# A change to a kernel

A Trainium2 kernel in Tile. Each change is traced through the code before it is run; then its result is given, and at the end why.

## The inputs

From the reference program:

~~~python
D_MODEL = 2048
BATCH = 1
SEQ = 256
DEPTH = 1
D_MIX = D_MODEL
CONV_W = D_MIX // 2
CONV_GROUPS = 16
GLA_HEADS = 4
GLA_DV = D_MIX - CONV_W
HEAD_V = GLA_DV // GLA_HEADS
GLA_DK = GLA_DV // 2
HEAD_K = GLA_DK // GLA_HEADS
GATE_RANK = 16
GATE_TAU = 16
CHUNK = 64
CONV_K = 3
D_FF = 5632
EPS = 1e-6
D_IN = 3 * CONV_W + 2 * GLA_DK + 2 * GLA_DV + GATE_RANK
kernel_name = "hybrid_conv_gla_convffn_adaln"
_drawn_inputs = setup_inputs
def setup_inputs(seed: int = 0) -> dict:
    key = jax.random.key(seed)
    ks = jax.random.split(key, 20)
    n = jax.random.normal
    f = jnp.float32
    L = DEPTH
    return {
        "x": n(ks[0], (BATCH, SEQ, D_MODEL), f),
        "c": n(ks[1], (BATCH, D_MODEL), f),
        "w_mod": n(ks[2], (L, D_MODEL, 6 * D_MODEL), f) * (0.5 * D_MODEL ** -0.5),
        "b_mod": 0.01 * n(ks[3], (L, 6 * D_MODEL), f),
        "mix_pre_w": 1.0 + 0.05 * n(ks[4], (L, D_MODEL), f),
        "mix_post_w": 1.0 + 0.05 * n(ks[5], (L, D_MODEL), f),
        "w_in": n(ks[6], (L, D_MODEL, D_IN), f) * D_MODEL ** -0.5,
        "conv_w": n(ks[7], (L, CONV_K, CONV_W), f) * CONV_K ** -0.5,
        "gate_w2": n(ks[8], (L, GATE_RANK, GLA_DK), f) * GATE_RANK ** -0.5,
        "gate_b": 0.01 * n(ks[9], (L, GLA_DK), f),
        "gla_norm_w": 1.0 + 0.05 * n(ks[10], (L, HEAD_V), f),
        "w_out": n(ks[11], (L, D_MIX, D_MODEL), f) * D_MIX ** -0.5,
        "ffn_pre_w": 1.0 + 0.05 * n(ks[12], (L, D_MODEL), f),
        "ffn_post_w": 1.0 + 0.05 * n(ks[13], (L, D_MODEL), f),
        "w_up": n(ks[14], (L, D_MODEL, 2 * D_FF), f) * D_MODEL ** -0.5,
        "ffn_conv_w": n(ks[15], (L, CONV_K, 2 * D_FF), f) * CONV_K ** -0.5,
        "w_down": n(ks[16], (L, D_FF, D_MODEL), f) * D_FF ** -0.5,
    }
def setup_inputs(seed=0):
    import zlib
    import numpy as np
    out = dict(_drawn_inputs(seed))
    spreads = {}
    factors = {'b_mod': 3.431,
     'mix_post_w': 3.486,
     'gate_b': 8.0,
     'gla_norm_w': 7.809,
     'ffn_pre_w': 2.985,
     'ffn_post_w': 3.92}
    for name, (base, spread) in spreads.items():
        noise = np.random.default_rng([zlib.crc32(name.encode()), seed]).standard_normal(out[name].shape)
        drawn = base * np.exp(spread * noise) if base else spread * noise
        out[name] = __import__('jax').numpy.asarray(drawn.astype(out[name].dtype))
    for name, factor in factors.items():
        out[name] = (out[name] * factor).astype(out[name].dtype)
    return out
~~~

## The kernel

This version passes the check below.

~~~python
from contextlib import ExitStack
import concourse.bass as bass
from concourse import mybir
from concourse._compat import with_exitstack
F32 = mybir.dt.float32
F32R = mybir.dt.float32r
BF16 = mybir.dt.bfloat16
U8 = mybir.dt.uint8
AF = mybir.ActivationFunctionType
ALU = mybir.AluOpType
AX = mybir.AxisListType
P = 128
D = 2048
T = 256
KT = D // P
DFF = 5632
EPS = 1e-6
NMIX = 48
HEADS = 4
TAU = 16.0
QS = 128.0 ** -0.5
CHUNKS = (2, 4, 5, 5)
NMASK = 6
NBIG = 26
GEND = -3
FULL = (6, 10, 14)
NRAW = 4
NHI = 3
NLO = 2
NHF = 3
class Unit:
    def __init__(self, prep, low, mm, fin=()):
        self.prep, self.low, self.mm, self.fin = prep, low, mm, fin
        self.early, self.pre, self.mid, self.late = [], [], [], []
def spread(steps, units):
    places = [p for u in units for p in (u.early, u.mid)]
    for i, f in enumerate(steps):
        places[i * len(places) // len(steps)].append(f)
def drive(units):
    due = {}
    n = len(units)
    units[0].prep()
    units[0].low()
    units[1].prep()
    for i, u in enumerate(units):
        for f in u.early:
            f()
        if i + 2 < n:
            units[i + 2].prep()
        if i + 1 < n:
            units[i + 1].low()
        for f in u.pre:
            f()
        u.mm()
        for f in u.mid:
            f()
        for f in due.pop(i, ()):
            f()
        for f in u.late:
            f()
        for lag, f in enumerate(u.fin):
            due.setdefault(i + 1 + lag, []).append(f)
    for i in sorted(due):
        for f in due[i]:
            f()
@with_exitstack
def layer_kernel(ctx: ExitStack, tc, x, c, w_mod, b_mod, mix_pre_w, mix_post_w, w_in, conv_w, gate_w2, gate_b,
                 gla_norm_w, w_out, ffn_pre_w, ffn_post_w, w_up, ffn_conv_w, w_down, ident_in, masks_in, out):
    nc = tc.nc
    x, out = x[0], out[0]
    w_mod, w_in, w_out, w_up, w_down = w_mod[0], w_in[0], w_out[0], w_up[0], w_down[0]
    const = ctx.enter_context(tc.tile_pool(name="const", bufs=1))
    small = ctx.enter_context(tc.tile_pool(name="small", bufs=1))
    big = ctx.enter_context(tc.tile_pool(name="big", bufs=NBIG))
    wts = ctx.enter_context(tc.tile_pool(name="wts", bufs=2))
    psp = ctx.enter_context(tc.tile_pool(name="psp", bufs=8, space=bass.MemoryType.PSUM))
    uid = [0]
    def nm(s):
        uid[0] += 1
        return f"{s}_{uid[0]}"
    def slot(shape, dt=F32):
        return big.tile(shape, dt, tag="big", name=nm("big"))
    def bank(shape):
        return psp.tile(shape, F32, tag="ps", name=nm("ps"))
    def col(n, name, dt=F32):
        return const.tile([P, n], dt, tag=name, name=name)
    def raw_tile(shape):
        return wts.tile(shape, F32, tag="raw", name=nm("raw"), bufs=NRAW)
    def stt(o, a, s, b, op0=ALU.mult, op1=ALU.add):
        nc.vector.scalar_tensor_tensor(o, a, s, b, op0=op0, op1=op1)
    def high(raw, shape):
        hi = wts.tile(shape, F32R, tag="wh", name=nm("wh"), bufs=NHI)
        nc.scalar.copy(hi, raw)
        return hi
    def low(raw, hi, shape):
        lo = wts.tile(shape, F32R, tag="wl", name=nm("wl"), bufs=NLO)
        nc.vector.tensor_sub(lo, raw, hi.bitcast(F32))
        return lo
    c_sb = col(KT, "c_sb")
    nc.scalar.dma_start(c_sb, c.rearrange("b (p j) -> p (b j)", j=KT))
    c_act = col(KT, "c_act")
    nc.scalar.activation(c_act, c_sb, AF.Silu)
    ident = col(P, "ident")
    nc.scalar.dma_start(ident, ident_in)
    ones = col(P, "ones")
    nc.gpsimd.memset(ones, 1.0)
    eps_t = col(1, "eps_t")
    nc.gpsimd.memset(eps_t, EPS)
    xs = [[slot([P, 1024]) for _ in range(2)] for _ in range(2)]
    NSV = 58
    sv_r = const.tile([NSV, P], F32, tag="sv_r", name="sv_r")
    sv = col(NSV, "sv")
    def small_columns():
        ps = bank([P, NSV])
        nc.tensor.transpose(ps, sv_r, ident[:NSV, :NSV])
        nc.vector.tensor_copy(sv, ps)
    pre_c, fpre_c = sv[:, 0:16], sv[:, 16:32]
    def conv_c(k, o):
        return sv[:, 32 + k * 8 + o:33 + k * 8 + o]
    fcw = const.tile([P, 3, 88], F32, tag="fcw", name="fcw")
    def load_fcw():
        fr = slot([88, 3, P])
        nc.gpsimd.dma_start(fr, ffn_conv_w.rearrange("l k (o p) -> (l o) k p", p=P))
        ps = bank([P, 3, 88])
        for k in range(3):
            nc.tensor.transpose(ps[:, k, :], fr[:, k, :], ident[:88, :88])
        nc.scalar.copy(fcw, ps)
    gla = {}
    alr_w = const.tile([P, KT, 16], F32, tag="alr_w", name="alr_w")
    def load_small():
        nc.gpsimd.dma_start(sv_r[0:16, :], mix_pre_w.rearrange("l (o p) -> (l o) p", p=P))
        nc.gpsimd.dma_start(sv_r[16:32, :], ffn_pre_w.rearrange("l (o p) -> (l o) p", p=P))
        nc.gpsimd.dma_start(sv_r[32:56, :], conv_w.rearrange("l k (o p) -> (l k o) p", p=P))
        nc.gpsimd.dma_start(sv_r[56:58, :], gla_norm_w.rearrange("l (o p) -> (l o) p", p=P))
        nc.gpsimd.dma_start(alr_w, w_in[:, 6144:6160].rearrange("(k p) n -> p k n", p=P))
    def load_gate():
        gw = gla["w"] = slot([17, 512])
        nc.gpsimd.dma_start(gw[0:16, :], gate_w2[0])
        nc.gpsimd.dma_start(gw[16:17, :], gate_b)
    def load_x(t):
        for h in range(2):
            nc.sync.dma_start(xs[t][h], x[t * P:(t + 1) * P, h * 1024:(h + 1) * 1024])
    masks = const.tile([P, NMASK, P], U8, tag="masks", name="masks")
    def load_masks():
        masks_f = slot([P, NMASK, P])
        nc.gpsimd.dma_start(masks_f, masks_in)
        nc.vector.tensor_copy(masks, masks_f)
    reset = col(T, "reset")
    nc.gpsimd.memset(reset, 1.0)
    for i in range(4):
        nc.gpsimd.memset(reset[:, i * 64:i * 64 + 1], 0.0)
    w_mod_v = w_mod.rearrange("(p j) (s n) -> p j s n", j=KT, s=6)
    b_mod_v = b_mod.rearrange("l (s n) -> l s n", s=6)
    def mod_steps(s0, n, a, w, nj):
        accs, steps, cur = [], [], {}
        def step(j):
            if j == 0:
                if n * w <= 1024:
                    acc = slot([P, n, w])
                else:
                    acc = wts.tile([P, n, w], F32, tag="macc", name=nm("macc"), bufs=2)
                nc.gpsimd.memset(acc, 0.0)
                nc.gpsimd.dma_start(acc[0:1, :, :], b_mod_v[:, s0:s0 + n, a:a + w])
                cur["acc"] = acc
                accs.extend(acc[:, s, :] for s in range(n))
            if j % nj == 0:
                cur["r"] = raw_tile([P, nj, n, w])
                if nj == 1:
                    nc.sync.dma_start(cur["r"][:, 0, :, :], w_mod_v[:, j, s0:s0 + n, a:a + w])
                else:
                    for s in range(n):
                        nc.sync.dma_start(cur["r"][:, :, s, :], w_mod_v[:, j:j + nj, s0 + s, a:a + w])
            stt(cur["acc"], cur["r"][:, j % nj, :, :], c_act[:, j:j + 1], cur["acc"])
        return accs, [lambda j=j: step(j) for j in range(KT)]
    def mod_columns(accs, n, pre, tagname):
        ash = const.tile([P, 2 * n], F32, tag=tagname, name=nm("ash"))
        pss = []
        def products():
            for s in range(2):
                for i in range(n):
                    if i % 4 == 0:
                        pss.append((s, i, min(4, n - i), bank([P, 4, P])))
                    nc.tensor.matmul(pss[-1][3][:, i % 4, :], accs[s][:, i * P:(i + 1) * P], ones,
                                     start=True, stop=True)
        def columns():
            for s, i, m, ps in pss:
                d = ash[:, s * n + i:s * n + i + m]
                if s == 0:
                    nc.vector.tensor_copy(d, ps[:, :m, 0])
                else:
                    stt(d, ps[:, :m, 0], 1.0, pre[:, i:i + m], ALU.add, ALU.mult)
        return ash, products, columns
    def mod_rows(accs, post):
        res = []
        for h in range(2):
            g = slot([P, 1024])
            nc.gpsimd.dma_start(g, post[:, h * 1024:(h + 1) * 1024].rearrange("a n -> (a n)").partition_broadcast(P))
            for q in range(2):
                ps = bank([P, 512])
                s = slice(q * 512, (q + 1) * 512)
                nc.tensor.matmul(ps, ones, accs[0][:, h * 1024 + q * 512:h * 1024 + (q + 1) * 512],
                                 start=True, stop=True)
                nc.vector.tensor_mul(g[:, s], ps, g[:, s])
            res.append(g)
        return res
    def rstd_of(ss, n, name):
        s1 = small.tile([P, 1], F32, tag=name + "s", name=nm(name))
        nc.vector.tensor_reduce(s1, ss[:, :n], AX.X, ALU.add)
        r = small.tile([P, 1], F32, tag=name + "r", name=nm(name))
        nc.scalar.activation(r, s1, AF.Sqrt, bias=eps_t, scale=1.0 / D)
        nc.vector.reciprocal(r, r)
        return r
    def warm_sqrt():
        w = small.tile([P, 1], F32, tag="warm", name=nm("warm"))
        nc.scalar.activation(w, eps_t, AF.Sqrt)
    def square_sum(src, dst):
        jk = wts.tile([P, 512], BF16, tag="junk", name=nm("junk"), bufs=1)
        nc.scalar.activation(jk[:, :src.shape[-1]], src, AF.Square, accum_out=dst)
    def norm_diag(t, name):
        ss = small.tile([P, 4], F32, tag=name + "ss", name=nm(name))
        for h in range(4):
            square_sum(xs[t][h // 2][:, (h % 2) * 512:(h % 2 + 1) * 512], ss[:, h:h + 1])
        r = rstd_of(ss, 4, name)
        dg = small.tile([P, P], F32, tag=f"diag{t}", name=nm(name))
        nc.vector.tensor_scalar_mul(dg, ident, r)
        return dg
    def turn_norm(diags, kts):
        ps = bank([P, 2, T])
        for i, k in enumerate(kts):
            for t in range(2):
                nc.tensor.matmul(ps[:, i, t * P:(t + 1) * P],
                                 xs[t][k // 8][:, (k % 8) * P:(k % 8 + 1) * P], diags[t], start=True, stop=True)
        return ps
    def modulate(ps, kts, ash, n, base, hf):
        for i, k in enumerate(kts):
            b = k - base
            nc.scalar.activation(hf[:, i, :], ps[:, i, :], AF.Identity,
                                 bias=ash[:, b:b + 1], scale=ash[:, n + b:n + b + 1])
    def act_high(kts, hf, hts):
        j, i0, m = kts[0] // 2, kts[0] % 2, len(kts)
        if j not in hts:
            hts[j] = slot([P, 2, 2, T], F32R)
        d, src = hts[j][:, i0:i0 + m, :, :], hf[:, :m, :]
        nc.scalar.copy(d[:, :, 0, :], src)
        return d, src
    def act_low(d, src):
        nc.vector.tensor_sub(d[:, :, 1, :], src, d[:, :, 0, :].bitcast(F32))
    def hf_tile():
        return wts.tile([P, 2, T], F32, tag="hf", name=nm("hf"), bufs=NHF)
    def act_split(dst, src):
        nc.scalar.copy(dst[:, :, 0, :], src)
        nc.vector.tensor_sub(dst[:, :, 1, :], src, dst[:, :, 0, :].bitcast(F32))
    def pairs(a, b):
        res = []
        while a < b:
            e = min(b, a - a % 2 + 2)
            res.append(tuple(range(a, e)))
            a = e
        return res
    bounds = [0]
    for n in CHUNKS:
        bounds.append(bounds[-1] + n)
    names = ("cb0", "cb1", "cc0", "cc1", "cx0", "cx1", "q", "k", "v0", "v1", "r0", "r1")
    proj = {}
    alr = const.tile([17, T], F32, tag="alr", name="alr")
    nc.gpsimd.memset(alr, 1.0)
    hts, h32 = {}, {}
    hf0 = slot([P, CHUNKS[0], T])
    def evac(ci, pair, ps):
        name = names[pair // 2]
        if name not in proj:
            proj[name] = slot([P, 4, T])
        dst = proj[name][:, (pair % 2) * 2:(pair % 2) * 2 + 2, :]
        if ci == 0:
            nc.scalar.activation(dst, ps, AF.Copy, scale=QS if name == "q" else 1.0)
        elif name == "q":
            stt(dst, ps, QS, dst)
        else:
            nc.vector.tensor_add(dst, dst, ps)
    def modulate_chunk(ci, ash):
        k0, k1 = bounds[ci], bounds[ci + 1]
        kept = []
        def first():
            for kts in pairs(k0, k1):
                ps = turn_norm(dg1, kts)
                hf = hf0 if ci == 0 else hf_tile()
                modulate(ps, kts, ash, CHUNKS[ci], k0, hf)
                for i, k in enumerate(kts):
                    h32.setdefault(ci, {})[k] = hf[:, i, :]
                kept.append((kts, hf, act_high(kts, hf, hts) if ci else None))
        def second():
            ps = bank([P, T])
            for kts, hf, parts in kept:
                for i, k in enumerate(kts):
                    nc.tensor.matmul(ps[:16, :], alr_w[:, k, :], hf[:, i, :], start=(k == k0), stop=(k == k1 - 1))
                if parts:
                    act_low(*parts)
            if ci == 0:
                nc.vector.tensor_copy(alr[:16, :], ps[:16, :])
            else:
                nc.vector.tensor_add(alr[:16, :], alr[:16, :], ps[:16, :])
        return first, second
    def in_units(ci):
        k0, n = bounds[ci], CHUNKS[ci]
        if n <= 4:
            groups = [tuple(range(g, g + 4)) for g in list(range(24, 48, 4)) + list(range(0, 24, 4))]
        else:
            groups = [tuple(range(g, g + 3)) for g in (24, 27, 30, 33)] + [(36, 37), (38, 39)]
            for o, m in ((0, 3), (3, 3), (6, 2)):
                groups += [tuple(range(g + o, g + o + m)) for g in (8, 16, 0)]
            groups += [(40, 41, 42), (43, 44, 45), (46, 47)]
        banks = {}
        def unit(tiles, plain):
            m = len(tiles)
            cur = {}
            def prep():
                r = raw_tile([P, n, m * P])
                nc.sync.dma_start(r, w_in[k0 * P:(k0 + n) * P, tiles[0] * P:(tiles[-1] + 1) * P]
                                  .rearrange("(k p) n -> p k n", p=P))
                cur["w"] = (r,) if plain else (high(r, [P, n, m * P]),)
                cur["r"] = r
            def lows():
                if not plain:
                    cur["w"] += (low(cur["r"], cur["w"][0], [P, n, m * P]),)
            def mm():
                w = cur["w"]
                for o, nt in enumerate(tiles):
                    if nt // 2 not in banks:
                        banks[nt // 2] = bank([P, 2, T])
                    ps = banks[nt // 2][:, nt % 2, :]
                    cs = slice(o * P, (o + 1) * P)
                    for kk in range(n):
                        k = k0 + kk
                        st, sp = kk == 0, kk == n - 1
                        if plain:
                            nc.tensor.matmul(ps, w[0][:, kk, cs], h32[ci][k], start=st, stop=sp)
                        else:
                            ht = hts[k // 2]
                            nc.tensor.matmul(ps, w[0][:, kk, cs], ht[:, k % 2, 0, :], start=st, stop=False)
                            nc.tensor.matmul(ps, w[0][:, kk, cs], ht[:, k % 2, 1, :], start=False, stop=False)
                            nc.tensor.matmul(ps, w[1][:, kk, cs], ht[:, k % 2, 0, :], start=False, stop=sp)
            def fin():
                for nt in tiles:
                    if nt % 2 == 1:
                        evac(ci, nt // 2, banks[nt // 2])
            return Unit(prep, lows, mm, [fin])
        return [unit(g, ci == 0 or (ci == len(CHUNKS) - 1 and i in FULL)) for i, g in enumerate(groups)]
    mts = {}
    def conv_pair(i):
        s = slice((i % 2) * 2, (i % 2) * 2 + 2)
        def first():
            cb, cc, cx = (proj[n + str(i // 2)][:, s, :] for n in ("cb", "cc", "cx"))
            nc.vector.tensor_mul(cc, cc, cx)
            for j in range(2):
                nc.scalar.activation(cx[:, j, :], cc[:, j, :], AF.Copy, scale=conv_c(2, 2 * i + j))
            for tap, d in ((1, 1), (0, 2)):
                for j in range(2):
                    stt(cx[:, j, d:], cc[:, j, :T - d], conv_c(tap, 2 * i + j), cx[:, j, d:])
            nc.vector.tensor_mul(cb, cb, cx)
            mts[i] = slot([P, 2, 2, T], F32R)
            nc.scalar.copy(mts[i][:, :, 0, :], cb)
        def second():
            cb = proj["cb" + str(i // 2)][:, s, :]
            nc.vector.tensor_sub(mts[i][:, :, 1, :], cb, mts[i][:, :, 0, :].bitcast(F32))
        return first, second
    flat = lambda a: a.rearrange("p h t -> p (h t)")
    halves = lambda a, w: flat(a).rearrange("p (n a w) -> p n a w", a=2, w=w)
    def gla_gate0():
        b = gla["b"] = slot([P, HEADS, T])
        gla["qk"] = [(slot([P, HEADS, T]), slot([P, HEADS, T])) for _ in range(2)]
        qb, kb = gla["qk"][0]
        pss = []
        for hh in range(2):
            ps = bank([P, 2, T])
            for i in range(2):
                h = hh * 2 + i
                nc.tensor.matmul(ps[:, i, :], gla["w"][:, h * P:(h + 1) * P], alr, start=True, stop=True)
            pss.append(ps)
        gla["z"] = pss
    def gla_gate1():
        qb, kb = gla["qk"][0]
        for hh, ps in enumerate(gla["z"]):
            nc.scalar.activation(qb[:, hh * 2:hh * 2 + 2, :], ps, AF.Abs)
        nc.scalar.activation(kb, qb, AF.Exp, scale=-1.0)
        nc.scalar.activation(qb, kb, AF.Ln, bias=ones[:, 0:1])
    def gla_gate2():
        b, (qb, kb) = gla["b"], gla["qk"][0]
        for hh, ps in enumerate(gla["z"]):
            hs = slice(hh * 2, hh * 2 + 2)
            stt(kb[:, hs, :], ps, 0.0, qb[:, hs, :], ALU.min, ALU.subtract)
        for h in range(HEADS):
            nc.vector.tensor_tensor_scan(b[:, h, :], reset, kb[:, h, :], 0.0, ALU.mult, ALU.add)
        q2, k2 = gla["qk"][1]
        nc.gpsimd.memset(q2, 0.0)
        nc.gpsimd.memset(k2, 0.0)
    def gla_v(t):
        v = gla.setdefault("v", {})
        v[t] = slot([P, 1024])
        for g in range(2):
            ps = bank([P, 4, P])
            for i in range(4):
                nc.tensor.transpose(ps[:, i, :], proj[f"v{g}"][:, i, t * P:(t + 1) * P], ident)
            nc.scalar.copy(v[t][:, g * 512:(g + 1) * 512], ps)
    def gla_s():
        sa = slot([P, 2, HEADS, P])
        gla["s"] = [sa[:, 0, :, :], slot([P, HEADS, P]), sa[:, 1, :, :]]
        nc.gpsimd.memset(sa, 0.0)
    def gla_scores(kb, qb, jt, it):
        ps = bank([P, HEADS, P])
        for h in range(HEADS):
            nc.tensor.matmul(ps[:, h, :], kb[:, h, jt * P:(jt + 1) * P], qb[:, h, it * P:(it + 1) * P],
                             start=True, stop=True)
        return ps
    def mask_of(i):
        return masks[:, i:i + 1, :].to_broadcast([P, HEADS, P])
    def gla_level(lv):
        w = 1 << max(lv, 0)
        pss = []
        def tensors():
            return (gla["b"], *gla["qk"][lv % 2], proj["q"], proj["k"])
        def diff():
            b, qb, kb, q, k = tensors()
            if lv == 0:
                return
            if lv < 6:
                v3 = lambda a: flat(a).rearrange("p (n m) -> p n m", m=2 * w)
                r = halves(b, w)[:, :, 0, w - 1:w].to_broadcast([P, 512 // w, 2 * w])
                nc.vector.tensor_sub(v3(qb), v3(b), r)
            elif lv == 6:
                bl, kl = halves(b, w), halves(kb, w)
                r = bl[:, :, 0, w - 1:w].to_broadcast([P, 8, w])
                nc.vector.tensor_sub(kl[:, :, 0, :], bl[:, :, 0, :], r)
            else:
                r0, r1, r2 = (b[:, :, i:i + 1].to_broadcast([P, HEADS, 64]) for i in (63, 127, 191))
                nc.vector.tensor_sub(kb[:, :, 64:128], b[:, :, 64:128], r1)
                nc.vector.tensor_sub(kb[:, :, 0:64], b[:, :, 0:64], r0)
                nc.vector.tensor_sub(kb[:, :, 0:64], kb[:, :, 0:64], r1)
                nc.vector.tensor_add(qb[:, :, 192:256], b[:, :, 192:256], r2)
        def decay():
            b, qb, kb, q, k = tensors()
            if lv == 0:
                r = halves(b, 1)
                nc.vector.tensor_sub(halves(qb, 1)[:, :, 1, :], r[:, :, 1, :], r[:, :, 0, :])
                nc.scalar.activation(halves(qb, 1)[:, :, 1, :], halves(qb, 1)[:, :, 1, :], AF.Exp, scale=1.0 / TAU)
            elif lv < 6:
                nc.scalar.activation(halves(kb, w)[:, :, 0, :], halves(qb, w)[:, :, 0, :], AF.Exp, scale=-1.0 / TAU)
                nc.scalar.activation(halves(qb, w)[:, :, 1, :], halves(qb, w)[:, :, 1, :], AF.Exp, scale=1.0 / TAU)
            elif lv == 6:
                kl = halves(kb, w)[:, :, 0, :]
                nc.scalar.activation(kl, kl, AF.Exp, scale=-1.0 / TAU)
                nc.scalar.activation(halves(qb, w)[:, :, 1, :], halves(b, w)[:, :, 1, :], AF.Exp, scale=1.0 / TAU)
            else:
                nc.scalar.activation(kb[:, :, 0:128], kb[:, :, 0:128], AF.Exp, scale=-1.0 / TAU)
                nc.scalar.activation(qb[:, :, 128:192], b[:, :, 128:192], AF.Exp, scale=1.0 / TAU)
                nc.scalar.activation(qb[:, :, 192:256], qb[:, :, 192:256], AF.Exp, scale=1.0 / TAU)
        def mult():
            b, qb, kb, q, k = tensors()
            for o, a, i in ((kb, k, 0), (qb, q, 1)):
                if lv == 0 and i == 0:
                    continue
                d = halves(o, w)[:, :, i, :]
                nc.vector.tensor_mul(d, d, halves(a, w)[:, :, i, :])
        def products():
            b, qb, kb, q, k = tensors()
            if lv == -1:
                pss.extend(gla_scores(k, q, t, t) for t in range(2))
            elif lv == 7:
                pss.append(gla_scores(kb, qb, 0, 1))
            else:
                pss.extend(gla_scores(k if lv == 0 else kb, qb, t, t) for t in range(2))
        def put():
            s = gla["s"]
            if lv == 7:
                nc.scalar.copy(s[1], pss[0])
                return
            for t, ps in enumerate(pss):
                if lv >= 4:
                    for j0 in range(0, P, 2 * w):
                        nc.scalar.copy(s[2 * t][j0:j0 + w, :, j0 + w:j0 + 2 * w], ps[j0:j0 + w, :, j0 + w:j0 + 2 * w])
                else:
                    nc.vector.copy_predicated(s[2 * t], mask_of(lv + 1), ps)
        return diff, decay, mult, products, put
    def gla_out():
        st = {}
        def outputs():
            v, s = gla["v"], gla["s"]
            st["ss"] = small.tile([P, 2 * HEADS], F32, tag="gss", name="gss")
            st["ps"] = []
            for t in range(2):
                for g in range(2):
                    ps = bank([P, 2, 256])
                    for i in range(2):
                        h = g * 2 + i
                        hs = slice(h * 256, (h + 1) * 256)
                        if t == 0:
                            nc.tensor.matmul(ps[:, i, :], s[0][:, h, :], v[0][:, hs], start=True, stop=True)
                        else:
                            nc.tensor.matmul(ps[:, i, :], s[1][:, h, :], v[0][:, hs], start=True, stop=False)
                            nc.tensor.matmul(ps[:, i, :], s[2][:, h, :], v[1][:, hs], start=False, stop=True)
                    st["ps"].append(ps)
        def norms():
            ss = st["ss"]
            for t in range(2):
                for h in range(HEADS):
                    square_sum(st["ps"][2 * t + h // 2][:, h % 2, :], ss[:, t * 4 + h:t * 4 + h + 1])
            rs = small.tile([P, 2 * HEADS], F32, tag="grs", name="grs")
            nc.scalar.activation(rs, ss, AF.Sqrt, bias=eps_t, scale=1.0 / 256)
            nc.vector.reciprocal(rs, rs)
            st["rs"] = rs
        def scaled():
            rs = st["rs"]
            st["o"] = []
            for t in range(2):
                o = slot([P, 4, 256])
                for h in range(HEADS):
                    nc.scalar.activation(o[:, h, :], st["ps"][2 * t + h // 2][:, h % 2, :], AF.Copy,
                                         scale=rs[:, t * 4 + h:t * 4 + h + 1])
                st["o"].append(o)
        def turn(e2):
            st[e2] = ps = bank([P, 2, T])
            for i in range(2):
                for t in range(2):
                    nc.tensor.transpose(ps[:, i, t * P:(t + 1) * P], st["o"][t][:, e2, i * P:(i + 1) * P], ident)
        def gate(e2):
            r = proj[f"r{e2 // 2}"][:, (e2 % 2) * 2:(e2 % 2) * 2 + 2, :]
            for i in range(2):
                stt(r[:, i, :], st[e2][:, i, :], sv[:, 56 + i:57 + i], r[:, i, :], ALU.mult, ALU.mult)
            mts[4 + e2] = slot([P, 2, 2, T], F32R)
            act_split(mts[4 + e2], r)
        return outputs, norms, scaled, turn, gate
    def gate_silu(g):
        nc.scalar.activation(proj[f"r{g}"], proj[f"r{g}"], AF.Silu)
    ssy = [small.tile([P, 4], F32, tag=f"ssy{t}", name=f"ssy{t}") for t in range(2)]
    zs = [[None, None], [None, None]]
    gpw = []
    def z_part(t, n, ps):
        if zs[t][n // 2] is None:
            zs[t][n // 2] = slot([P, 1024])
        cs = slice((n % 2) * 512, (n % 2 + 1) * 512)
        square_sum(ps, ssy[t][:, n:n + 1])
        nc.vector.tensor_mul(zs[t][n // 2][:, cs], ps, gpw[n // 2][:, cs])
    def dense(ps, a, i, t, w, kk, ns, st, sp):
        ts_ = slice(t * P, (t + 1) * P)
        nc.tensor.matmul(ps, a[:, i, 0, ts_], w[0][:, kk, ns], start=st, stop=False)
        nc.tensor.matmul(ps, a[:, i, 0, ts_], w[1][:, kk, ns], start=False, stop=False)
        nc.tensor.matmul(ps, a[:, i, 1, ts_], w[0][:, kk, ns], start=False, stop=sp)
    def out_units(nh):
        pss, ws = {}, {}
        def block(k, t):
            for n in range(2):
                dense(pss[t, n], mts[k // 2], k % 2, t, ws[k // 2], k % 2, slice(n * 512, (n + 1) * 512),
                      k == 0, k == 15)
        def unit(k2):
            cur = {}
            def prep():
                r = raw_tile([P, 2, 1024])
                nc.sync.dma_start(r, w_out[k2 * 256:(k2 + 1) * 256, nh * 1024:(nh + 1) * 1024]
                                  .rearrange("(k p) n -> p k n", p=P))
                cur["w"] = (high(r, [P, 2, 1024]),)
                cur["r"] = r
            def lows():
                cur["w"] += (low(cur["r"], cur["w"][0], [P, 2, 1024]),)
            def mm():
                if not pss:
                    pss.update({(t, n): bank([P, 512]) for t in range(2) for n in range(2)})
                ws[k2] = cur["w"]
                todo = [(2 * k2, 0), (2 * k2, 1), (2 * k2 + 1, 0), (2 * k2 + 1, 1)]
                if k2 == 6:
                    todo = [(12, 0), (13, 0)]
                elif k2 == 7:
                    todo = [(14, 0), (15, 0), (12, 1), (13, 1), (14, 1), (15, 1)]
                for k, t in todo:
                    block(k, t)
            def fin():
                for t in range(2):
                    for n in range(2):
                        z_part(t, nh * 2 + n, pss[t, n])
            return Unit(prep, lows, mm, [fin] if k2 == 7 else [])
        return [unit(k2) for k2 in range(8)]
    h2 = {}
    gs = [None] * 11
    part = {}
    def ffn_stages(og, mode, pss):
        gi, val = og % 11, og >= 11
        ch = og * 4 if not val else 44 + gi * 4
        st = {}
        def taps(o0):
            for tap, d in ((1, 1), (0, 2)):
                for o in range(o0, o0 + 2):
                    stt(st["c"][:, o, d:], st["u"][o][:, :T - d], fcw[:, tap, ch + o:ch + o + 1], st["c"][:, o, d:])
        def first():
            if mode == "part":
                part[og] = slot([P, 4, T])
                for o in range(4):
                    nc.scalar.copy(part[og][:, o, :], pss[o])
                return
            st["u"] = pss
            if mode == "rest":
                st["u"] = [part[og][:, o, :] for o in range(4)]
                for u, ps in zip(st["u"], pss):
                    nc.vector.tensor_add(u, u, ps)
            st["c"] = slot([P, 4, T])
            if not val:
                gs[gi] = st["c"]
            for o in range(4):
                nc.scalar.activation(st["c"][:, o, :], st["u"][o], AF.Copy, scale=fcw[:, 2, ch + o:ch + o + 1])
            if mode == "all":
                taps(0)
        def second():
            if mode == "rest":
                taps(0)
            taps(2)
        def third():
            if val:
                nc.vector.tensor_mul(gs[gi], gs[gi], st["c"])
            else:
                nc.scalar.activation(st["c"], st["c"], AF.Silu)
        def both():
            first()
            second()
        return [first] if mode == "part" else [both, third] if og == 21 else [first, second, third]
    def up_units(og, ks, mode):
        c0 = og * 512 if og < 11 else DFF + (og - 11) * 512
        pss = []
        def unit(k0):
            cur = {}
            def prep():
                r = raw_tile([P, 4, 512])
                nc.sync.dma_start(r, w_up[k0 * P:(k0 + 4) * P, c0:c0 + 512].rearrange("(k p) n -> p k n", p=P))
                cur["w"] = (high(r, [P, 4, 512]),)
                cur["r"] = r
            def lows():
                cur["w"] += (low(cur["r"], cur["w"][0], [P, 4, 512]),)
            def mm():
                wh, wl = cur["w"]
                if k0 == ks[0]:
                    pss.extend(bank([P, T]) for _ in range(4))
                for kk in range(4):
                    k = k0 + kk
                    ht = h2[k // 2]
                    st, sp = (k == ks[0]), (k == ks[-1])
                    for o in range(4):
                        cs = slice(o * P, (o + 1) * P)
                        nc.tensor.matmul(pss[o], wh[:, kk, cs], ht[:, k % 2, 0, :], start=st, stop=False)
                        nc.tensor.matmul(pss[o], wh[:, kk, cs], ht[:, k % 2, 1, :], start=False, stop=False)
                        nc.tensor.matmul(pss[o], wl[:, kk, cs], ht[:, k % 2, 0, :], start=False, stop=sp)
            return Unit(prep, lows, mm, ffn_stages(og, mode, pss) if k0 + 4 > ks[-1] else [])
        return [unit(k0) for k0 in range(ks[0], ks[-1], 4)]
    NK = DFF // P
    LASTK = 4
    down = {"ps": {}}
    gts = {}
    def finish_row(t):
        r = rstd_of(ssy[t], 4, f"rz{t}")
        for h in range(2):
            stt(xs[t][h], zs[t][h], r, xs[t][h])
            nc.sync.dma_start(out[t * P:(t + 1) * P, h * 1024:(h + 1) * 1024], xs[t][h])
    def down_unit(k):
        cur = {}
        def prep():
            r = raw_tile([P, 2048])
            nc.sync.dma_start(r, w_down[k * P:(k + 1) * P, :])
            r3 = r.rearrange("p (k n) -> p k n", k=1)
            cur["r"] = r3
            if k < NK - LASTK:
                cur["w"] = (high(r3, [P, 1, 2048]),)
            else:
                down[k] = ([], [])
                for h in range(2):
                    hi = slot([P, 1, 1024], F32R)
                    nc.scalar.copy(hi, r3[:, :, h * 1024:(h + 1) * 1024])
                    down[k][0].append(hi)
            if k % 2 == 0:
                gts[k // 2] = slot([P, 2, 2, T], F32R)
                nc.scalar.copy(gts[k // 2][:, :, 0, :], gs[k // 4][:, k % 4:k % 4 + 2, :])
        def lows():
            if k < NK - LASTK:
                cur["w"] += (low(cur["r"], cur["w"][0], [P, 1, 2048]),)
            else:
                for h in range(2):
                    lo = slot([P, 1, 1024], F32R)
                    nc.vector.tensor_sub(lo, cur["r"][:, :, h * 1024:(h + 1) * 1024], down[k][0][h].bitcast(F32))
                    down[k][1].append(lo)
            if k % 2 == 0:
                g = gts[k // 2]
                nc.vector.tensor_sub(g[:, :, 1, :], gs[k // 4][:, k % 4:k % 4 + 2, :], g[:, :, 0, :].bitcast(F32))
        def mm():
            if k < NK - LASTK:
                down[k] = cur["w"]
                todo = {0: [(0, 0)], 1: [(1, 0), (0, 1), (1, 1)]}.get(k, [(k, 0), (k, 1)])
                for kk, t in todo:
                    for n in range(4):
                        if kk == 0:
                            down["ps"][t, n] = bank([P, 512])
                        dense(down["ps"][t, n], gts[kk // 2], kk % 2, t, down[kk], 0,
                              slice(n * 512, (n + 1) * 512), kk == 0, False)
            elif k == NK - 1:
                for t in range(2):
                    for n in range(4):
                        for kl in range(NK - LASTK, NK):
                            his, los = down[kl]
                            dense(down["ps"][t, n], gts[kl // 2], kl % 2, t, (his[n // 2], los[n // 2]), 0,
                                  slice((n % 2) * 512, (n % 2 + 1) * 512), False, kl == NK - 1)
        def fin():
            for t in range(2):
                zs[t][0] = zs[t][1] = None
            for t in range(2):
                for n in range(4):
                    z_part(t, n, down["ps"][t, n])
                finish_row(t)
        return Unit(prep, lows, mm, [fin] if k == NK - 1 else [])
    accs, steps = mod_steps(0, 2, bounds[0] * P, CHUNKS[0] * P, 4)
    dg1 = []
    for j, f in enumerate(steps):
        f()
        if j in (0, 4):
            load_x(j // 4)
        if j == 0:
            load_small()
        if j in (7, 11):
            dg1.append(norm_diag(j // 4 - 1, f"n1{j // 4 - 1}"))
    small_columns()
    ash, products, columns = mod_columns(accs, CHUNKS[0], pre_c[:, :CHUNKS[0]], "ash0")
    products()
    columns()
    for f in modulate_chunk(0, ash):
        f()
    chunks = [in_units(ci) for ci in range(len(CHUNKS))]
    outs = [out_units(nh) for nh in range(2)]
    owait = outs[0] + outs[1]
    allin = [u for c in chunks for u in c] + owait
    ends = []
    for c in chunks:
        ends.append((ends[-1] if ends else 0) + len(c))
    at = 0
    for ci in range(1, len(CHUNKS)):
        n, us = CHUNKS[ci], chunks[ci - 1]
        st = {}
        st["accs"], steps = mod_steps(0, 2, bounds[ci] * P, n * P, 2 if n <= 4 else 1)
        spread(steps, allin[at:ends[ci - 1] - 3])
        at = ends[ci - 1] - 3
        def cols(ci=ci, n=n, st=st):
            st["ash"], products, st["columns"] = mod_columns(st["accs"], n, pre_c[:, bounds[ci]:bounds[ci + 1]], f"ash{ci}")
            products()
        def mod0(ci=ci, st=st):
            st["columns"]()
            st["m"] = modulate_chunk(ci, st["ash"])
            st["m"][0]()
        us[-2].early.append(cols)
        us[-2].late.append(mod0)
        us[-1].mid.append(lambda st=st: st["m"][1]())
    tail = chunks[-1] + owait
    gacc, gsteps = mod_steps(2, 1, 0, 2048, 1)
    spread(gsteps, allin[at:ends[-1] + GEND])
    owait[max(GEND + 1, 4)].late.append(lambda: gpw.extend(mod_rows(gacc, mix_post_w)))
    f1, fsteps = mod_steps(3, 2, 0, 1024, 1)
    spread(fsteps, allin[ends[-1] + GEND:-3])
    st_f = {}
    def f_columns(i, accs):
        st_f[i], products, columns = mod_columns(accs, 8, fpre_c[:, i * 8:i * 8 + 8], f"ashf{i}")
        products()
        columns()
    chunks[1][0].late.append(load_gate)
    chunks[1][0].late.append(load_masks)
    tail[0].late.append(gla_gate0)
    tail[1].early.append(gla_gate1)
    tail[1].late.append(gla_gate2)
    levels = [-1, 0, 1, 2, 3, 4, 5, 6, 7]
    tail[3].late.append(gla_s)
    tail[7].late.append(lambda: gla_v(0))
    tail[8].late.append(lambda: gla_v(1))
    G0 = 3
    for i, lv in enumerate(levels):
        diff, decay, mult, products, put = gla_level(lv)
        if lv >= 0:
            tail[G0 + i].late.append(diff)
            tail[G0 + i + 1].early.append(decay)
            tail[G0 + i + 1].late.append(mult)
        tail[G0 + i + 2].early.append(products)
        tail[G0 + i + 2].late.append(put)
    outputs, norms, scaled, turn, gate = gla_out()
    GO = G0 + len(levels) + 3
    tail[GO].early.append(outputs)
    tail[GO].late.append(norms)
    tail[GO + 1].early.append(scaled)
    tail[17].late.append(lambda: gate_silu(0))
    tail[18].late.append(lambda: gate_silu(1))
    for e in range(4):
        tail[18 + e // 2].late.append(lambda e=e: gate(e))
    for e in range(4):
        tail[17 + e // 2].late.append(lambda e=e: turn(e))
    for i, u in enumerate((9, 12, 13, 15)):
        c1, c2 = conv_pair(i)
        tail[u].late.append(c1)
        tail[u + 1].late.append(c2)
    owait[8].late.append(warm_sqrt)
    owait[9].late.append(load_fcw)
    A = [0, 11, 1, 12, 2, 13, 3, 14, 4, 15]
    s1 = [u for og in A for u in up_units(og, range(8), "part")]
    rest = [[u for og in (g, g + 11) for u in up_units(og, range(8, 16), "rest")] for g in range(5)]
    full = [[u for og in (g, g + 11) for u in up_units(og, range(16), "all")] for g in range(5, 11)]
    s2 = []
    for i in range(6):
        s2 += (rest[i] if i < 5 else []) + full[i]
    def second_norm():
        owait[-1].fin[0]()
        owait[-1].fin = []
        f_columns(0, f1)
        dg2 = []
        for t in range(2):
            ry = rstd_of(ssy[t], 4, f"ry{t}")
            for q in range(4):
                s = slice((q % 2) * 512, (q % 2 + 1) * 512)
                stt(xs[t][q // 2][:, s], zs[t][q // 2][:, s], ry, xs[t][q // 2][:, s])
            dg2.append(norm_diag(t, f"n2{t}"))
        st_f["dg"] = dg2
        norm_part(0, dg2)
    def norm_part(i, dg2):
        for k in range(i * 8, i * 8 + 8, 2):
            hf = hf_tile()
            modulate(turn_norm(dg2, (k, k + 1)), (k, k + 1), st_f[i], 8, i * 8, hf)
            act_low(*act_high((k, k + 1), hf, h2))
    s1[0].pre.append(second_norm)
    f2, fsteps2 = mod_steps(3, 2, 1024, 1024, 1)
    spread(fsteps2, s1[:-2])
    def rest_norm():
        f_columns(1, f2)
        norm_part(1, st_f["dg"])
    s1[-1].pre.append(rest_norm)
    gacc2, gsteps2 = mod_steps(5, 1, 0, 2048, 1)
    spread(gsteps2, s2[4:60])
    def rows2():
        gpw[:] = mod_rows(gacc2, ffn_post_w)
    s2[61].late.append(rows2)
    downs = [down_unit(k) for k in range(NK)]
    downs[4].late.append(warm_sqrt)
    drive([u for c in chunks for u in c] + owait + s1 + s2 + downs)
_INS = ['x', 'c', 'w_mod', 'b_mod', 'mix_pre_w', 'mix_post_w', 'w_in', 'conv_w', 'gate_w2', 'gate_b', 'gla_norm_w',
        'w_out', 'ffn_pre_w', 'ffn_post_w', 'w_up', 'ffn_conv_w', 'w_down']
_OUTS = [((1, 256, 2048), 'float32')]
def _constants():
    import numpy as np
    j = np.arange(P)[:, None]
    i = np.arange(P)[None, :]
    masks = np.zeros((P, NMASK, P), np.float32)
    masks[:, 0] = i == j
    for lv in range(NMASK - 1):
        w = 1 << lv
        m = (i // (2 * w) == j // (2 * w)) & (i // w % 2 == 1) & (j // w % 2 == 0)
        masks[:, lv + 1] = m
    return {"ident": np.eye(P, dtype=np.float32), "masks": masks}
def build(nc, tc_args=None, arrays=None):
    import concourse.tile as _tile
    args = []
    for name, a in arrays.items():
        args.append(nc.dram_tensor(f"in_{name}_dram", a.shape, mybir.dt.from_np(a.dtype), kind="ExternalInput").ap())
    for i, (shape, dtype) in enumerate(_OUTS):
        args.append(nc.dram_tensor(f"out_{i}_dram", shape, getattr(mybir.dt, dtype), kind="ExternalOutput").ap())
    with _tile.TileContext(nc, **(tc_args or {})) as tc:
        with tc.manual_schedule():
            layer_kernel(tc, *args)
def kernel(**inputs):
    import numpy as np
    import concourse.bacc as bacc
    from concourse.bass_utils import run_bass_kernel_spmd
    arrays = {name: np.ascontiguousarray(inputs[name]) for name in _INS}
    arrays.update(_constants())
    nc = bacc.Bacc("TRN2", target_bir_lowering=False, num_devices=1)
    build(nc, None, arrays)
    r = run_bass_kernel_spmd(nc, [{f"in_{n}_dram": a for n, a in arrays.items()}], core_ids=[0])
    return r.results[0]["out_0_dram"]
~~~

## The check

Each version is built for the chip and then run in the instruction-level simulator with its race detector on. The run must end, and the outputs must be finite and agree with the reference within bounds. A version can fail by a data race, a semaphore race, a deadlock, NaN or inf, wrong values, a read of memory that it has not written, or a refusal by the build. The simulator fills memory that was never written with NaN and refuses most reads of bytes that still belong to an earlier tile. Tile gives a tile its slot at its first write; tiles of one tag take their slots in the order in which the code first writes them, while other ready work may be reordered; a deadlock over slots is found when the kernel is built.

## Change 1, to the kernel above

~~~diff
--- before.py
+++ after.py
@@ -21,8 +21,11 @@
 QS = 128.0 ** -0.5
 CHUNKS = (2, 4, 5, 5)
 NMASK = 6
+XRE = 10
+GPW2 = 8
+NA = 10
 NBIG = 26
-GEND = -3
+MODS = (9, 21, 39, 57, 73)
 FULL = (6, 10, 14)
 NRAW = 4
 NHI = 3
@@ -106,7 +109,7 @@
     nc.gpsimd.memset(ones, 1.0)
     eps_t = col(1, "eps_t")
     nc.gpsimd.memset(eps_t, EPS)
-    xs = [[slot([P, 1024]) for _ in range(2)] for _ in range(2)]
+    xs = [[None, None], [None, None]]
     NSV = 58
     sv_r = const.tile([NSV, P], F32, tag="sv_r", name="sv_r")
     sv = col(NSV, "sv")
@@ -139,6 +142,7 @@
         nc.gpsimd.dma_start(gw[16:17, :], gate_b)
     def load_x(t):
         for h in range(2):
+            xs[t][h] = slot([P, 1024])
             nc.sync.dma_start(xs[t][h], x[t * P:(t + 1) * P, h * 1024:(h + 1) * 1024])
     masks = const.tile([P, NMASK, P], U8, tag="masks", name="masks")
     def load_masks():
@@ -647,7 +651,7 @@
             return Unit(prep, lows, mm, ffn_stages(og, mode, pss) if k0 + 4 > ks[-1] else [])
         return [unit(k0) for k0 in range(ks[0], ks[-1], 4)]
     NK = DFF // P
-    LASTK = 4
+    LASTK = 3
     down = {"ps": {}}
     gts = {}
     def finish_row(t):
@@ -737,8 +741,8 @@
         n, us = CHUNKS[ci], chunks[ci - 1]
         st = {}
         st["accs"], steps = mod_steps(0, 2, bounds[ci] * P, n * P, 2 if n <= 4 else 1)
-        spread(steps, allin[at:ends[ci - 1] - 3])
-        at = ends[ci - 1] - 3
+        spread(steps, allin[at:MODS[ci - 1]])
+        at = MODS[ci - 1]
         def cols(ci=ci, n=n, st=st):
             st["ash"], products, st["columns"] = mod_columns(st["accs"], n, pre_c[:, bounds[ci]:bounds[ci + 1]], f"ash{ci}")
             products()
@@ -751,10 +755,10 @@
         us[-1].mid.append(lambda st=st: st["m"][1]())
     tail = chunks[-1] + owait
     gacc, gsteps = mod_steps(2, 1, 0, 2048, 1)
-    spread(gsteps, allin[at:ends[-1] + GEND])
-    owait[max(GEND + 1, 4)].late.append(lambda: gpw.extend(mod_rows(gacc, mix_post_w)))
+    spread(gsteps, allin[at:MODS[3]])
+    owait[max(MODS[3] + 1 - ends[-1], 4)].late.append(lambda: gpw.extend(mod_rows(gacc, mix_post_w)))
     f1, fsteps = mod_steps(3, 2, 0, 1024, 1)
-    spread(fsteps, allin[ends[-1] + GEND:-3])
+    spread(fsteps, allin[MODS[3]:MODS[4]])
     st_f = {}
     def f_columns(i, accs):
         st_f[i], products, columns = mod_columns(accs, 8, fpre_c[:, i * 8:i * 8 + 8], f"ashf{i}")
@@ -794,14 +798,15 @@
         tail[u].late.append(c1)
         tail[u + 1].late.append(c2)
     owait[8].late.append(warm_sqrt)
+    for t in range(2):
+        owait[XRE + t].late.append(lambda t=t: load_x(t))
     owait[9].late.append(load_fcw)
-    A = [0, 11, 1, 12, 2, 13, 3, 14, 4, 15]
+    A = [0, 11, 1, 12, 2, 13, 3, 14, 4, 15][:NA]
     s1 = [u for og in A for u in up_units(og, range(8), "part")]
-    rest = [[u for og in (g, g + 11) for u in up_units(og, range(8, 16), "rest")] for g in range(5)]
-    full = [[u for og in (g, g + 11) for u in up_units(og, range(16), "all")] for g in range(5, 11)]
     s2 = []
-    for i in range(6):
-        s2 += (rest[i] if i < 5 else []) + full[i]
+    for g in (0, 5, 1, 6, 2, 7, 3, 8, 4, 9, 10):
+        for og in (g, g + 11):
+            s2 += up_units(og, range(8, 16), "rest") if og in A else up_units(og, range(16), "all")
     def second_norm():
         owait[-1].fin[0]()
         owait[-1].fin = []
@@ -822,18 +827,18 @@
             act_low(*act_high((k, k + 1), hf, h2))
     s1[0].pre.append(second_norm)
     f2, fsteps2 = mod_steps(3, 2, 1024, 1024, 1)
-    spread(fsteps2, s1[:-2])
+    spread(fsteps2, allin[MODS[4]:] + s1[:-2])
     def rest_norm():
         f_columns(1, f2)
         norm_part(1, st_f["dg"])
     s1[-1].pre.append(rest_norm)
     gacc2, gsteps2 = mod_steps(5, 1, 0, 2048, 1)
-    spread(gsteps2, s2[4:60])
+    spread(gsteps2, s2[4:58])
     def rows2():
         gpw[:] = mod_rows(gacc2, ffn_post_w)
-    s2[61].late.append(rows2)
     downs = [down_unit(k) for k in range(NK)]
     downs[4].late.append(warm_sqrt)
+    downs[GPW2].late.append(rows2)
     drive([u for c in chunks for u in c] + owait + s1 + s2 + downs)
 _INS = ['x', 'c', 'w_mod', 'b_mod', 'mix_pre_w', 'mix_post_w', 'w_in', 'conv_w', 'gate_w2', 'gate_b', 'gla_norm_w',
         'w_out', 'ffn_pre_w', 'ffn_post_w', 'w_up', 'ffn_conv_w', 'w_down']
~~~

### Trace

1. The hunks, in order.
   - Constants: `XRE`, `GPW2`, `NA` and `MODS` are added and `GEND` is dropped.
   - `xs` becomes a table of `None`.
   - `load_x` now takes `slot([P, 1024])` itself (tag "big", 26 slots).
   - `LASTK` goes 4 -> 3, which touches "big", "wh" and "wl" tiles in the last down units.
   - The chunk `spread` calls use `MODS[ci - 1]`.
   - The `gacc` and `f1` spreads and the place of the first `mod_rows` use `MODS[3]`, `MODS[4]`.
   - `load_x(t)` is repeated at `owait[10]` and `owait[11]` (4 "big" tiles, 4 DMAs on sync).
   - `A` is sliced by `NA`, and the `s2` list is built another way.
   - The `f2` spread starts at `allin[MODS[4]:]` (tags "macc" and "raw").
   - The `gacc2` spread becomes `s2[4:58]`.
   - `rows2` moves from `s2[61].late` to `downs[GPW2].late`, that is `downs[8]` (2 "big" tiles, 4 "ps" banks).

2. Constants against the old expressions. `in_units` gives 12 groups for n = 2 and 12 for n = 4. For n = 5 it gives 4 + 2 + 9 + 3 = 18, twice. So `ends = [12, 24, 42, 60]`, and with 16 out units `allin` has 76 entries. The old cuts were 9, 21, 39, then 60 - 3 = 57 and 76 - 3 = 73, which equals `MODS`. `max(57 + 1 - 60, 4)` is 4, the same owait index as before. Every use of `GEND` is replaced, so no name is left undefined.

3. `xs` at `None`: does anything read it before a load? The prologue runs `load_x(0)` at j = 0 and `load_x(1)` at j = 4. `norm_diag` comes at j = 7 and 11. `turn_norm` looks `xs[t]` up when called, and chunk 3's call sits at `chunks[2][-2].late`, unit 40. All of these find tiles.

4. Reload at `owait[10]` and `owait[11]`, units 70 and 71. The last read of the first copy is the chunk 3 `turn_norm` at unit 40. The next reader is `second_norm` in `s1[0].pre`, unit 76, whose residual `stt` and `norm_diag` see the new tiles through `xs[t][q // 2]`. Values are the same rows of `x`, which nothing writes. Slot demand: in the old code the four tiles were held through units 40 to 70 as well, so the new count is at most the old one there. No added "big" tile pushes it over. This closes.

5. `f2` moved earlier: does its accumulator find a "macc" slot? n*w = 2048, so it takes "macc" with `bufs=2`. The order of "macc" tiles is ci 2, ci 3, `gacc`, `f1`, `f2`, `gacc2`. `f2` first writes at unit 73 and needs `gacc` done; `gacc` is last read by `mod_rows` at `owait[4].late`, unit 64. `gacc2` starts at `s2[4]` and needs `f1` done, last read in `s1[0].pre`. Both hold. The 16 steps fall over (3 + 18) * 2 = 42 places, at most one raw tile per place, less dense than before.

6. `A` and `s2`. `A[:10]` is the whole list. The g order 0, 5, 1, 6, ..., 9, 10 with `og in A` reproduces rest and full: 10 groups of 2 units plus 12 groups of 4, 68 units. 16 steps in `s2[4:58]` finish before any reader.

7. `LASTK = 3`. Units 41, 42 and 43 keep `hi`/`lo` pairs in "big", 4 tiles each, 12 instead of 16. Unit 40 takes the ordinary branch with "wh" and "wl". At k = 43 the loop runs kl = 41..43 using `gts[20]`, `gts[21]`; `gts[20]` is written in unit 40's `prep` and `lows`. Start flags: `kk == 0` only, stop at kl == 43. It closes and lowers slot demand.

8. `rows2` at `downs[8].late`. It calls `mod_rows(gacc2, ffn_post_w)`, where each of four trips does `ps = bank([P, 512])` followed by `nc.tensor.matmul(ps, ones, ...)`. The pool is `tc.tile_pool(name="psp", bufs=8, ...)` and every bank uses `tag="ps"`. The Trainium skill's PSUM page gives 8 banks of 2 KiB per partition, and [P, 512] F32 is exactly one. How many are held at this moment?

9. Down phase by hand. At k = 0, `todo` is `[(0, 0)]`, and `kk == 0` takes `down["ps"][0, n]` for n = 0..3: 4 banks. At k = 1, `todo` is `[(1, 0), (0, 1), (1, 1)]`; the entry (0, 1) has `kk == 0` and takes `down["ps"][1, n]`: 4 more. From `downs[1].mm()` all 8 are held. Middle trip k = 8: `(8, 0), (8, 1)` accumulate into all eight with `start` false. Last trip k = 43 closes them with `kl == NK - 1`. The readers are `z_part(t, n, down["ps"][t, n])` in `fin`, due only after unit 43.

10. Can the ninth "ps" tile get a slot? Its first write comes after `downs[8].mm()` in code order, and first writes of one tag keep that order, so it cannot slip ahead of the eight accumulators. It needs a release of one of them. The release needs the accumulator's last accesses: the matmuls of units 9 to 43 and the `z_part` reads. Those matmuls are issued on the tensor engine behind the `mod_rows` matmul, because `build` puts the kernel under `tc.manual_schedule()`. Besides, `z_part` reads `gpw[n // 2][:, cs]`, which `nc.vector.tensor_mul(g[:, s], ps, g[:, s])` in `mod_rows` must first produce. So the ninth bank waits for `fin`, and `fin` waits for the ninth bank. This is a closed cycle.

11. Contrast with the old place, `s2[61]`. Units `s2[60:64]` belong to og = 10 and hold 4 banks of [P, T]. Units 56 to 59 are og 20, whose `ffn_stages` finish one to three units later, by about unit 62. `first` and `second` are the stages that read its PSUM, at units 60 and 61, before `late`. So four banks were free there. None are free at `downs[8]`.

12. "big" slots at `downs[8]`: `gpw`'s two tiles are taken later than in the old code, and the old code carried them through the same units with larger `LASTK`. No separate failure arises.

13. Ranking. The sure fault is the PSUM slot cycle of step 10, which does not depend on timing or data. The reload, the `MODS` table, `f2` and `LASTK` hold up. No NaN or race is met before it, because slot waits are resolved while the kernel is built. The forecast is a deadlock found at build, on the first bank asked for by `mod_rows` in `downs[8].late`.

Verdict before the run: it deadlocks (chance of passing: 2 in 100).

### Result

The version deadlocked.

~~~text
DeadlockException: Deadlock detected!
Tile raw_1127_10020 (needed by I-10021, InstDMACopy from kernel.py::666) is waiting for a slot of tag 'raw' of pool 'wts' (bufs=4); all of that tag's slots are held by raw_1107_9878, raw_1117_9926, raw_1120_9957, raw_1124_9989.
Tile ps_1112_9912 (needed by I-9913, InstMatmult from kernel.py::205) is waiting for a slot of tag 'ps' of pool 'psp' (bufs=8); all of that tag's slots are held by ps_1073_9610, ps_1074_9614, ps_1075_9618, ps_1076_9622, ps_1081_9658, ps_1082_9662, ps_1083_9666, ps_1084_9670.
Tile wh_1121_9959 (needed by I-9960, InstTensorCopy from kernel.py::96) is waiting for a slot of tag 'wh' of pool 'wts' (bufs=3); all of that tag's slots are held by wh_1105_9849, wh_1108_9880, wh_1118_9928.
If the tiles on a line above must be live at the same time, raise bufs= for their tag or give some of them another tag.
  line 874, in kernel: build(nc, None, arrays)
  line 864, in build: with _tile.TileContext(nc, **(tc_args or {})) as tc:
~~~

## Trying a fix

Step 10 found it: `ps_1112_9912` waits at `mod_rows`, line 205, while eight `ps` accumulators, `ps_1073_9610` to `ps_1084_9670`, fill `bufs=8`. A repair needs a place before `downs[1].mm()` takes the second four; `downs[0].late` is the latest unit with a bank free.

~~~diff
--- before.py
+++ after.py
@@ -23,5 +23,5 @@
 NMASK = 6
 XRE = 10
-GPW2 = 8
+GPW2 = 0
 NA = 10
 NBIG = 26
~~~

At `downs[0]`, `drive` runs `mm` (four banks), then the due `both` of og 21, the last reader of its four banks, then `late`. `mod_rows` gets those four and its multiplies release them before `downs[1].mm()`. The "big" tiles then number about 20 of 26: 11 `gs`, 4 `xs`, 2 `gts`, one conv tile, 2 `gpw`. A fault in `LASTK = 3` or the reload, hidden so far, is the remaining risk; both counts look lower than before. Chance of passing: 90 in 100.

The patched version passed the check.

The pass confirms the bank cycle as the fault, and the patch cures it for the check: in code order `mod_rows` ends before the second four banks are asked for. The two `gpw` tiles come eight units earlier than the change wanted. "the latest unit with a bank free" is false: `downs[1].early` also runs before that `mm`. By the count of banks `s2[61].late` would also serve; that was not run with this change. The reload and `LASTK = 3` were not tested alone; nothing was run on a chip.

## Why change 1 failed

The rule, from the code and the build's message, is that a tile cannot be first written while all of its tag's slots are held; a release that itself depends on that write never comes. Before the change `rows2` stood at `s2[61].late`, where only og 10 held banks, so four were free and none of the down accumulators had yet been taken.

On a chip. The build stops while the instructions are being ordered, so no program exists and nothing reaches a chip.

The trace in hindsight. Steps 8 to 10 decided it, and they hold. Recounted: `ends` is 12, 24, 42, 60 and `allin` has 76 entries, `s2` has 68 units with og 10 at 60 to 63, and the `f2` places are 21 * 2 = 42. The first build stopped too early to settle the doubts about `LASTK = 3`, and before any run could check the values of the `xs` reload or `f2`. The patched version keeps all three and passes, so none of them broke the check in that combination. Step 12's view of the "big" slots is borne out only in part: the patched version holds the two `gpw` tiles through `downs[8]`, but takes them at `downs[0]`.

To carry over. When a block that takes tiles of a tag, such as PSUM banks, is moved to another point in the schedule, count the slots of that tag held at that point. If too few are free, check that enough holders can be released without waiting for the moved block or for work issued behind it.
